# A change to a kernel

A Trainium2 kernel in Tile. Each change is traced through the code before it is run; then its result is given, and at the end why.

## The inputs

From the reference program:

~~~python
D_MODEL = 1024
BATCH = 1
SEQ = 2048
DEPTH = 1
GLA_HEADS = 4
GLA_DK = 64
GLA_DV = 128
GLA_QK_WIDTH = GLA_HEADS * GLA_DK
GLA_WIDTH = GLA_HEADS * GLA_DV
GATE_RANK = 16
GATE_NORMALIZER = 16.0
CHUNK = 64
CONV_WIDTH = D_MODEL // 2
CONV_GROUPS = 8
CONV_K = 3
MIX_WIDTH = GLA_WIDTH + CONV_WIDTH
D_FF = int(math.ceil(8 * D_MODEL / 3 / 256) * 256)
NORM_EPS = 1e-6
COL_Q = GLA_QK_WIDTH
COL_K = GLA_QK_WIDTH
COL_V = GLA_WIDTH
COL_G = GLA_WIDTH
COL_A = GATE_RANK
COL_CB = CONV_WIDTH
COL_CC = CONV_WIDTH
COL_CH = CONV_WIDTH
IN_COLS = COL_Q + COL_K + COL_V + COL_G + COL_A + COL_CB + COL_CC + COL_CH
kernel_name = "hymba_gla_shortconv_block"
_drawn_inputs = setup_inputs
def setup_inputs(seed: int = 0) -> dict:
    key = jax.random.key(seed)
    ks = jax.random.split(key, 16)
    f32 = jnp.float32
    n = lambda k, shape, scale: (jax.random.normal(k, shape, f32) * scale)
    return {
        "x": n(ks[0], (BATCH, SEQ, D_MODEL), 1.0),
        "norm1_g": 1.0 + n(ks[1], (DEPTH, D_MODEL), 0.02),
        "w_in": n(ks[2], (DEPTH, D_MODEL, IN_COLS), D_MODEL ** -0.5),
        "w_gate_up": n(ks[3], (DEPTH, GATE_RANK, GLA_QK_WIDTH), GATE_RANK ** -0.5),
        "b_gate": n(ks[4], (DEPTH, GLA_QK_WIDTH), 0.01),
        "gla_norm_g": 1.0 + n(ks[5], (DEPTH, GLA_DV), 0.02),
        "conv_w": n(ks[6], (DEPTH, CONV_K, CONV_WIDTH), CONV_K ** -0.5),
        "w_out": n(ks[7], (DEPTH, MIX_WIDTH, D_MODEL), MIX_WIDTH ** -0.5),
        "norm2_g": 1.0 + n(ks[8], (DEPTH, D_MODEL), 0.02),
        "w_ffn_gate": n(ks[9], (DEPTH, D_MODEL, D_FF), D_MODEL ** -0.5),
        "w_ffn_up": n(ks[10], (DEPTH, D_MODEL, D_FF), D_MODEL ** -0.5),
        "w_ffn_down": n(ks[11], (DEPTH, D_FF, D_MODEL), D_FF ** -0.5),
        "norm_f_g": 1.0 + n(ks[12], (D_MODEL,), 0.02),
    }
def setup_inputs(seed=0):
    import zlib
    import numpy as np
    out = dict(_drawn_inputs(seed))
    spreads = {}
    factors = {'b_gate': 8.0, 'gla_norm_g': 6.834, 'norm2_g': 4.98, 'norm_f_g': 2.887}
    for name, (base, spread) in spreads.items():
        noise = np.random.default_rng([zlib.crc32(name.encode()), seed]).standard_normal(out[name].shape)
        drawn = base * np.exp(spread * noise) if base else spread * noise
        out[name] = __import__('jax').numpy.asarray(drawn.astype(out[name].dtype))
    for name, factor in factors.items():
        out[name] = (out[name] * factor).astype(out[name].dtype)
    return out
~~~

## The kernel

This version passes the check below.

~~~python
from contextlib import ExitStack
from collections import deque
from itertools import chain
import concourse.bass as bass
import concourse.tile as tile
from concourse import mybir
from concourse._compat import with_exitstack
from concourse.masks import make_identity
F32 = mybir.dt.float32
F32R = mybir.dt.float32r
U32 = mybir.dt.uint32
AF = mybir.ActivationFunctionType
ALU = mybir.AluOpType
PSUM = bass.MemoryType.PSUM
DRAM = bass.MemoryType.DRAM
P = 128
D = 1024
SEQ = 2048
PB = 512
NB = SEQ // PB
KD = D // P
PT = PB // P
HEADS = 4
DFF = 2816
NF = DFF // P
GROUPS = (0, 2, 5, 8)
LAST_GROUP = GROUPS[-1]
EPS = 1e-6
PRODUCTS = [
    ("A11", "B11"), ("S1", "T1"), ("S2", "T2"), ("A12", "B21"),
    ("S3", "T3"), ("S4", "B22"), ("A22", "T4"),
]
LATER = ("B21", "T3", "B22", "T4")
C_G1, C_G2, C_GF, C_BG, C_GN, C_CW = 0, 8, 16, 24, 26, 27
N_SMALL = 39
@with_exitstack
def tile_hymba_block(ctx, tc, x, xt, win, wa, wgu, wout, wffn, wdown, wdown_first, small, out):
    nc = tc.nc
    act, dve, pool, pe = nc.scalar, nc.vector, nc.gpsimd, nc.tensor
    def pool_of(name, bufs, **kw):
        return ctx.enter_context(tc.tile_pool(name=name, bufs=bufs, **kw))
    const = pool_of("const", 1)
    opp = pool_of("opp", 28)
    rawp = pool_of("rawp", 2)
    wqp = pool_of("wqp", 4)
    tp = pool_of("tp", 9)
    tiny = pool_of("tiny", 2)
    ps = pool_of("ps", 8, space=PSUM)
    dram = pool_of("dram", 1, space=DRAM)
    mixing = ExitStack()
    mixer = mixing.enter_context(tc.tile_pool(name="mixer", bufs=1))
    mtiny = mixing.enter_context(tc.tile_pool(name="mtiny", bufs=2))
    bx = [mixing.enter_context(tc.tile_pool(name="bx", bufs=11)), None]
    ident = mixer.tile([P, P], F32, name="ident")
    make_identity(nc, ident)
    ones = const.tile([P, P], F32, name="ones")
    dve.memset(ones[:], 1.0)
    mask = mixer.tile([P, 2, P], F32, name="mask")
    dve.memset(mask[:], 1.0)
    pool.affine_select(
        out=mask[:], in_=mask[:], compare_op=ALU.is_ge, fill=0.0, base=0,
        pattern=[[0, 2], [1, P]], channel_multiplier=-1,
    )
    one_t = ones[:, 0:1]
    eps = const.tile([P, 1], F32, name="eps")
    dve.memset(eps[:], EPS)
    sml = const.tile([P, N_SMALL], F32, name="sml")
    nc.sync.dma_start(sml[:], small)
    wgu_sb = mixer.tile([P, 256], F32, name="wgu_sb")
    wa_sb = mixer.tile([P, (KD + 1) * 64], F32R, name="wa_sb")
    dve.memset(wa_sb[:, KD * 64 :].bitcast(F32), 0.0)
    scores = mixer.tile([P, HEADS, P], F32, name="scores")
    dve.memset(scores[:], 0.0)
    carry = mixer.tile([P, HEADS, P], F32, name="carry")
    dve.memset(carry[:], 0.0)
    state = [mixer.tile([P, P], F32, name=f"state{i}") for i in range(2)]
    halo = mixer.tile([P, 4, 2], F32, name="halo")
    dve.memset(halo[:], 0.0)
    def scratch(name, n):
        return [
            [dram.tile([P, PB], F32, name=f"{name}{b}_{i}") for i in range(n)] for b in range(NB)
        ]
    s_kq, s_d, s_v, s_g = scratch("sk", 4), scratch("sd", 2), scratch("sv", 4), scratch("sg", 4)
    s_x1 = scratch("sx", KD)
    s_mix = [[dram.tile([P, 2, PB], F32, name=f"sm{b}_{k}") for k in range(4)] for b in range(NB)]
    s_gla = [dram.tile([P, HEADS, 2, PB], F32, name=f"sgla{b}") for b in range(NB)]
    s_act = [
        [
            {
                n: dram.tile([P, 2, PB], F32, name=f"sa{half}_{m}_{n}")
                for n in ("B11", "B12", "B21", "B22", "T1", "T2", "T3", "T4")
            }
            for m in range(NF // 2)
        ]
        for half in range(2)
    ]
    s_h2 = {n: [dram.tile([P, PB], F32, name=f"sf{n}_{k}") for k in range(4)] for n in LATER}
    s_h2p = {
        n: [dram.tile([P, 2, PB], F32, name=f"sh{n}_{k}") for k in range(4)] for _, n in PRODUCTS
    }
    s_h1 = {
        n: [dram.tile([P, 2, PB], F32, name=f"si{n}_{k}") for k in range(4)] for _, n in PRODUCTS
    }
    s_rb = [dram.tile([P, PB], F32, name=f"srb{b}") for b in range(NB)]
    def col(c):
        return sml[:, c : c + 1]
    def bank(name="mm"):
        return ps.tile([P, PB], F32, name=name, tag="mm")
    def tt(name):
        return tp.tile([P, PB], F32, name=name, tag="t")
    def bt(name, shape=(P, PB)):
        return bx[0].tile(list(shape), F32, name=name, tag="b")
    def load(dst, src):
        return nc.sync.dma_start(dst, src)
    def store(dst, src):
        return nc.sync.dma_start(dst, src)
    last_hi, raw_loads = [], []
    def split(src, hi, lo):
        last_hi[:] = [act.activation(hi, src, AF.Copy)]
        return dve.tensor_tensor(lo, src, hi.bitcast(F32), ALU.subtract)
    def rsqrt(y, v, l, y0):
        act.activation(l, v, AF.Ln)
        act.activation(y0, l, AF.Exp, scale=-0.5)
        newton(y, v, l, y0)
    def newton(y, v, l, y0):
        dve.tensor_tensor(l, y0, y0, ALU.mult)
        dve.scalar_tensor_tensor(l, l, -0.5, v, ALU.mult, ALU.mult)
        dve.scalar_tensor_tensor(y, l, 1.5, y0, ALU.add, ALU.mult)
    def column_rstd(ssq, n, rb=None):
        rb = ssq if rb is None else rb
        tot = bank("tot")
        pe.matmul(tot[:], ones[:], ssq[:], start=True, stop=True)
        finish_rstd(rb, tot, n)
        return rb
    def finish_rstd(v, tot, n, rb=None):
        l, y0 = bt("l"), bt("y0")
        act.activation(l[:], tot[:], AF.Ln, bias=eps[:], scale=1.0 / n)
        act.activation(y0[:], l[:], AF.Exp, scale=-0.5)
        dve.tensor_scalar(v[:], tot[:], 1.0 / n, EPS, ALU.mult, ALU.add)
        newton((v if rb is None else rb)[:], v[:], l[:], y0[:])
    background = []
    pace, ahead, hurry = [0], [], []
    def step():
        while background:
            try:
                next(background[0])
                return
            except StopIteration:
                background.pop(0)
    def tick():
        pace[0] += 1
        if pace[0] % 2 == 0 or hurry:
            step()
        elif ahead and pace[0] % 4 == 1:
            next(ahead[0], None)
    def unhurried():
        hurry.clear()
        yield
    def drain_background(until=lambda: False):
        while background and not until():
            step()
    def split_op(src):
        o = opp.tile([P, 2, PB], F32R, name="op", tag="op")
        split(src, o[:, 0, :], o[:, 1, :])
        return o
    def no_operands():
        return {b: [] for _, b in PRODUCTS}
    def combine(src, g, rb, put):
        order = [kj for k in range(4) for kj in ((k, 0), (k, 1), (k + 4, 1), (k + 4, 0))]
        ahead = deque()
        def fetch():
            if order:
                k, j = order.pop(0)
                h = bt("h")
                load(h[:], src(k, j))
                ahead.append((k, j, h))
        def quad():
            k, j, h = ahead.popleft()
            fetch()
            return scaled(col(g + k), rb[j], h)
        fetch()
        fetch()
        for k in range(4):
            b11 = quad()
            put("B11", k, b11)
            yield
            b12, t1 = quad(), bt("t1")
            pool.tensor_tensor(t1[:], b12[:], b11[:], ALU.subtract)
            put("T1", k, t1)
            yield
            b22 = quad()
            pool.tensor_tensor(t1[:], b22[:], t1[:], ALU.subtract)
            put("T2", k, t1)
            yield
            pool.tensor_tensor(b12[:], b22[:], b12[:], ALU.subtract)
            put("T3", k, b12)
            yield
            b21 = quad()
            put("B21", k, b21)
            yield
            pool.tensor_tensor(t1[:], b21[:], t1[:], ALU.subtract)
            put("T4", k, t1)
            yield
            put("B22", k, b22)
            yield
    def build_first(quad, w, later):
        ops = {b: [] for _, b in PRODUCTS}
        h, o = {}, {}
        quarters = ("A11", "A12"), ("A21", "A22")
        los = []
        for j in range(2):
            for r in range(2):
                o[r, j] = bank()
            for k in range(KD):
                with ExitStack() as stack:
                    if len(los) > 1:
                        stack.enter_context(tc.issue_after(los[-2].ins))
                    h[k, j] = quad(k, j)
                x = opp.tile([P, 2, PB], F32R, name="op", tag="op")
                los.append(split(h[k, j][:], x[:, 0, :], x[:, 1, :]))
                if (j, k) == (0, 3):
                    rbs[1] = column_rstd(later, D)
                name = ("B11", "B12")[j] if k < 4 else ("B21", "B22")[j]
                ops.setdefault(name, []).append(x)
                c = slice(k % 4 * P, (k % 4 + 1) * P)
                for r in range(2):
                    q = w[quarters[r][k // 4]]
                    pe.matmul(o[r, j][:], q[:, 0, c], x[:, 0, :], start=k == 0, stop=False)
                    pe.matmul(o[r, j][:], q[:, 0, c], x[:, 1, :], start=False, stop=False)
                    pe.matmul(o[r, j][:], q[:, 1, c], x[:, 0, :], start=False, stop=k == KD - 1)
        for k in range(4):
            t1 = bt("t1")
            b11, b12, b21, b22 = h[k, 0], h[k, 1], h[k + 4, 0], h[k + 4, 1]
            for n, y, a, b in (
                ("T1", t1, b12, b11), ("T2", t1, b22, t1), ("T3", b12, b22, b12), ("T4", t1, b21, t1)
            ):
                pool.tensor_tensor(y[:], a[:], b[:], ALU.subtract)
                ops[n].append(split_op(y[:]))
        return ops, [(r, j, o[r, j], True) for j in range(2) for r in range(2)]
    def weight_quarter(src):
        n = src.shape[-1]
        h = wqp.tile([P, 2, PB], F32R, name="wq", tag="wq")[:, :, 0:n]
        split(src, h[:, 0, :], h[:, 1, :])
        return h
    def raw_weights(src):
        n = src.shape[-1]
        raw = rawp.tile([P, 4 * PB], F32, name="raw", tag="raw")[:, 0 : 4 * n]
        raw = raw.rearrange("p (a n) -> p a n", a=4)
        raw_loads.append(load(raw, src))
        return raw
    def unit_weights(src):
        raw = raw_weights(src)
        n = src.shape[-1]
        a11, a12, a22, a21 = [raw[:, i, :] for i in range(4)]
        s1 = rawp.tile([P, PB], F32, name="s1", tag="s1", bufs=1)[:, 0:n]
        w = {"A11": weight_quarter(a11)}
        pool.tensor_tensor(s1, a21, a22, ALU.add)
        pool.tensor_tensor(a21, a11, a21, ALU.subtract)
        pool.tensor_tensor(a11, s1, a11, ALU.subtract)
        w["S1"] = weight_quarter(s1)
        w["S2"] = weight_quarter(a11)
        w["A12"] = weight_quarter(a12)
        w["S3"] = weight_quarter(a21)
        pool.tensor_tensor(a12, a12, a11, ALU.subtract)
        w["S4"] = weight_quarter(a12)
        w["A22"] = weight_quarter(a22)
        return w
    def product_step(o, w, op, k, first):
        n = len(op)
        c = slice(k * P, (k + 1) * P)
        wh, wl = w[:, 0, c], w[:, 1, c]
        xh, xl = op[k][:, 0, :], op[k][:, 1, :]
        pe.matmul(o[:], wh, xh, start=first and k == 0, stop=False, skip_group_check=True)
        pe.matmul(o[:], wh, xl, start=False, stop=False, skip_group_check=True)
        return pe.matmul(o[:], wl, xh, start=False, stop=k == n - 1, skip_group_check=True)
    def unit(src, ops, into=None):
        w = unit_weights(src)
        def mul(i, o=None):
            first = o is None
            o = bank() if first else o
            n, m = PRODUCTS[i]
            for k in range(len(ops[m])):
                product_step(o, w[n], ops[m], k, first)
            tick()
            return o
        def copied(name, o, at):
            t = tt(name) if into is None else into[at]
            act.activation(t[:], o[:], AF.Copy)
            return t
        def plus(t, o):
            dve.tensor_tensor(t[:], o[:], t[:], ALU.add)
            return t
        oa = mul(0)
        c11 = copied("c11", oa, (0, 0))
        ob = mul(1)
        c22 = copied("c22", ob, (1, 1))
        mul(2, oa)
        c12 = copied("c12", oa, (0, 1))
        plus(c11, mul(3))
        mul(4, oa)
        plus(c22, oa)
        mul(5, ob)
        plus(c12, ob)
        mul(6, oa)
        if into is not None:
            copied("c21", oa, (1, 0))
        return [(0, 0, c11, False), (1, 1, c22, False), (0, 1, c12, False), (1, 0, oa, True)]
    def settled(c, in_psum):
        if not in_psum:
            return c
        s = tt("c11")
        act.activation(s[:], c[:], AF.Copy)
        return s
    last_silu = []
    def silu(c, in_psum):
        s = tt("sg") if in_psum else c
        last_silu[:] = [act.activation(s[:], c[:], AF.Silu)]
        return s
    rbs = {}
    def row_stats(b):
        ssq = mtiny.tile([P, PT, 2], F32, name="ssq", tag="ssq")
        for t in range(PT):
            for e in range(2):
                xn = bt("xn")
                r0 = b * PB + t * P
                load(xn[:], x[r0 : r0 + P, e * PB : (e + 1) * PB])
                act.activation(xn[:], xn[:], AF.Square, accum_out=ssq[:, t, e : e + 1])
            yield
        v, l, y0 = [mtiny.tile([P, PT], F32, name=n, tag=n) for n in ("msq", "rl", "ry")]
        dve.tensor_tensor(v[:], ssq[:, :, 0], ssq[:, :, 1], ALU.add)
        dve.tensor_scalar(v[:], v[:], 1.0 / D, EPS, ALU.mult, ALU.add)
        rsqrt(v[:], v[:], l[:], y0[:])
        rb_ps = bank("rb_ps")
        for t in range(PT):
            rep = mtiny.tile([P, P], F32, name="rep", tag="rep")
            dve.tensor_copy(rep[:], v[:, t : t + 1].to_broadcast([P, P]))
            pe.transpose(rb_ps[:, t * P : (t + 1) * P], rep[:], ident[:])
        rb = bt("rb2")
        act.activation(rb[:], rb_ps[:], AF.Copy)
        store(s_rb[b][:], rb[:])
    raws, first_weights, last_load = {}, {}, []
    def first_stats():
        for j in range(2):
            for k in range(KD):
                h = bt("h") if j else tt("h")
                raws[j, k] = h
                last_load[:] = [load(h[:], xt[j, :, k, :])]
            if j == 0:
                raw = raw_weights(win[0])
        ssq = [tiny.tile([P, PB], F32, name="rb2", tag="rb") for _ in range(2)]
        for j in range(2):
            for k in range(KD):
                if k == 0:
                    act.activation(ssq[j][:], raws[j, k][:], AF.Square)
                else:
                    q = opp.tile([P, 2, PB], F32, name="q", tag="op")
                    act.activation(q[:, 0, :], raws[j, k][:], AF.Square)
                    add = pool if j else dve
                    add.tensor_tensor(ssq[j][:], ssq[j][:], q[:, 0, :], ALU.add)
            if j == 0:
                rbs[0] = column_rstd(ssq[0], D)
                for n, i in (("A11", 0), ("A21", 3), ("A12", 1), ("A22", 2)):
                    first_weights[n] = weight_quarter(raw[:, i, :])
        return ssq[1]
    def scaled(g, rb, h):
        dve.scalar_tensor_tensor(h[:], h[:], g, rb[:], ALU.mult, ALU.mult)
        return h
    def gate_weights():
        raw = bt("wa", (P, KD, 32))
        load(raw[:], wa)
        w = wa_sb[:, 0 : KD * 64].rearrange("p (k e c) -> p k e c", e=2, c=32)
        split(raw[:], w[:, :, 0, :], w[:, :, 1, :])
        yield
    def build_h(later):
        def quad(k, j):
            return scaled(col(C_G1 + k), rbs[j], raws[j, k])
        return build_first(quad, first_weights, later)
    def h1_ahead():
        rb = []
        for j in range(2):
            r = tiny.tile([P, PB], F32, name="rb2", tag="rb")
            load(r[:], s_rb[2 + j][:])
            rb.append(r)
        def put(n, k, h):
            hi, lo = [bx[0].tile([P, PB], F32R, name=e, tag="b") for e in ("hi", "lo")]
            split(h[:], hi[:], lo[:])
            for e, y in enumerate((hi, lo)):
                store(s_h1[n][k][:, e, :], y[:].bitcast(F32))
        yield from combine(lambda k, j: xt[2 + j, :, k, :], C_G1, rb, put)
    def load_pairs(src):
        ops = no_operands()
        for _, n in PRODUCTS:
            ops[n] = [load_pair(p) for p in src[n]]
        return ops
    def load_pair(src):
        o = opp.tile([P, 2, PB], F32R, name="op", tag="op")
        load(o[:].bitcast(F32), src[:])
        return o
    def gate(half, ops):
        for j, names in enumerate((("B11", "B21"), ("B11", "T1", "B22"))):
            a = bank("a_ps")
            for i, n in enumerate(names):
                k0 = 4 if n in ("B21", "B22") else 0
                for k in range(4):
                    w = wa_sb[:, (k0 + k) * 64 : (k0 + k) * 64 + P]
                    for e in range(2):
                        pe.matmul(
                            a[:], w, ops[n][k][:, e, :], start=(i, k, e) == (0, 0, 0),
                            stop=i == len(names) - 1 and k == 3 and e == 1,
                            skip_group_check=True,
                        )
            a_sb = bt("a_sb")
            act.activation(a_sb[:], a[:], AF.Copy)
            yield
            yield from forget_gate(2 * half + j, a_sb)
    def forget_gate(b, a_sb):
        em, dn, el = [
            mtiny.tile([P, 2, PT], F32, name=n, tag=n, bufs=4) for n in ("em", "dn", "el")
        ]
        for i in range(2):
            z = bank("z")
            pe.matmul(
                z[:], wgu_sb[0:64, i * P : (i + 1) * P], a_sb[0:64, :], start=True, stop=True
            )
            bg = col(C_BG + i)
            t1, t2 = bt("g1"), bt("g2")
            act.activation(t1[:], z[:], AF.Abs, bias=bg)
            dve.tensor_scalar(t2[:], z[:], bg, 0.0, ALU.add, ALU.min)
            act.activation(t1[:], t1[:], AF.Exp, scale=-1.0)
            act.activation(t1[:], t1[:], AF.Ln, bias=one_t)
            dve.tensor_tensor(t2[:], t2[:], t1[:], ALU.subtract)
            for t in range(PT):
                s = slice(t * P, (t + 1) * P)
                dve.tensor_tensor_scan(t1[:, s], ones[:], t2[:, s], 0.0, ALU.mult, ALU.add)
            bs = t1.rearrange("p (a b) -> p a b", b=P)
            dd = t2.rearrange("p (a b) -> p a b", b=P)
            act.activation(em[:, i, :], bs[:, :, 63], AF.Exp, scale=1.0 / 16.0)
            dve.tensor_tensor(dd, bs, bs[:, :, 63:64].to_broadcast([P, PT, P]), ALU.subtract)
            act.activation(el[:, i, :], dd[:, :, P - 1], AF.Exp, scale=1.0 / 16.0)
            dve.tensor_tensor(dn[:, i, :], em[:, i, :], el[:, i, :], ALU.mult)
            store(s_d[b][i][:], t2[:])
            yield
        decays[b] = em, dn, el
    def in_proj(half, ops, first):
        def units():
            for u in range(12):
                with ExitStack() as stack:
                    if half == 0 and u == 1:
                        stack.enter_context(tc.issue_after(last_load[0].ins))
                    yield first if u == 0 and first else unit(win[u], ops)
        units = units()
        for dst, i0 in ((s_kq, 0), (s_kq, 2), (s_v, 0), (s_v, 2)):
            for r, j, c, p in next(units):
                store(dst[2 * half + j][i0 + r][:], settled(c, p)[:])
        for i0 in (0, 2):
            for r, j, c, p in next(units):
                store(s_g[2 * half + j][i0 + r][:], silu(c, p)[:])
        background.append(gla_half(half))
        for i0 in (0, 2):
            cc = {(r, j): settled(c, p) for r, j, c, p in next(units)}
            ch = {(r, j): c for r, j, c, _ in next(units)}
            for r in range(2):
                i = i0 + r
                for j in range(2):
                    s = tp.tile([P, PB + 2], F32, name="u", tag="t")
                    dve.tensor_tensor(s[:, 2:], ch[r, j][:], cc[r, j][:], ALU.mult)
                    dve.tensor_copy(s[:, 0:2], halo[:, i, :])
                    dve.tensor_copy(halo[:, i, :], s[:, PB : PB + 2])
                    y = cc[r, j]
                    dve.tensor_scalar(y[:], s[:, 0:PB], col(C_CW + i), None, ALU.mult)
                    for n in (1, 2):
                        dve.scalar_tensor_tensor(
                            y[:], s[:, n : n + PB], col(C_CW + 4 * n + i), y[:], ALU.mult, ALU.add
                        )
            for r, j, c, _ in next(units):
                y = cc[r, j]
                dve.tensor_tensor(y[:], c[:], y[:], ALU.mult)
                hi = tp.tile([P, PB], F32R, name="hi", tag="t")
                split(y[:], hi[:], y[:].bitcast(F32R))
                dst = s_mix[2 * half + j][i0 + r]
                store(dst[:, 0, :], hi[:].bitcast(F32))
                store(dst[:, 1, :], y[:])
    def gla_half(half):
        chunks = [(b, t) for b in (2 * half, 2 * half + 1) for t in range(PT)]
        with tc.issue_after(last_silu[0].ins):
            tables = act.preload_act_table_set("natural_log_exp_and_others")
        with tc.issue_after(tables.ins):
            nxt = gla_load(*chunks[0])
        o = None
        for n, (b, t) in enumerate(chunks):
            cur = nxt
            s = gla_scores(b, t, *cur)
            yield
            if o is not None:
                gla_finish(*chunks[n - 1], *o)
                yield
            if n + 1 < len(chunks):
                nxt = gla_load(*chunks[n + 1])
            o = gla_outputs(b, t, *s)
            yield
        gla_finish(b, t, *o)
        done.add((b, t))
        yield
    decays = {}
    done = set()
    def gla_load(b, t):
        s = slice(t * P, (t + 1) * P)
        kq, e, vt, g = [bt(n, (P, 4, P)) for n in ("kq", "ee", "vt", "gt")]
        for dst, src in ((kq, s_kq[b]), (e[:, 2:4, :], s_d[b]), (vt, s_v[b]), (g, s_g[b])):
            for i, r in enumerate(src):
                load(dst[:, i, :], r[:, s])
        act.activation(e[:, 0:2, :], e[:, 2:4, :], AF.Exp, scale=-1.0 / 16.0)
        act.activation(e[:, 2:4, :], e[:, 2:4, :], AF.Exp, scale=1.0 / 16.0)
        dve.tensor_tensor(kq[:, 0:2, :], kq[:, 0:2, :], e[:, 0:2, :], ALU.mult)
        dve.scalar_tensor_tensor(
            kq[:, 2:4, :], kq[:, 2:4, :], 0.125, e[:, 2:4, :], ALU.mult, ALU.mult
        )
        return kq, e, vt, g
    def gla_scores(b, t, kq, kt, v, g):
        sc = [ps.tile([P, 2, P], F32, name="sc", tag="mm") for _ in range(2)]
        for i in range(2):
            for e in range(2):
                r = slice(64 * e, 64 * e + 64)
                pe.matmul(sc[e][:, i, :], kq[r, i, :], kq[r, 2 + i, :], start=True, stop=True)
        smv = scores.rearrange("p (i e) c -> p e i c", e=2)
        for e in range(2):
            dve.copy_predicated(smv[:, e], mask[:].bitcast(U32), sc[e][:])
        kt_ps = ps.tile([P, 2, P], F32, name="kt_ps", tag="mm")
        for i in range(2):
            pe.transpose(kt_ps[:, i, :], kq[:, i, :], ident[:])
        v_ps = ps.tile([P, HEADS, P], F32, name="v_ps", tag="mm")
        for h in range(HEADS):
            pe.transpose(v_ps[:, h, :], v[:, h, :], ident[:])
        act.activation(kt[:, 0:2, :], kt_ps[:], AF.Copy)
        act.activation(v[:], v_ps[:], AF.Copy)
        if b or t:
            em = decays[b][0]
            for h in range(HEADS):
                i, r = h // 2, slice(64 * (h % 2), 64 * (h % 2) + 64)
                act.activation(carry[r, h, :], state[i][r, :], AF.Copy, scale=em[r, i, t : t + 1])
        return kq, kt, v, g
    def gla_outputs(b, t, kq, kt, v, g):
        first = b == 0 and t == 0
        _, dn, el = decays[b]
        o = ps.tile([P, HEADS, P], F32, name="o_ps", tag="mm")
        for h in range(HEADS):
            pe.matmul(o[:, h, :], scores[:, h, :], v[:, h, :], start=True, stop=first)
            if not first:
                pe.matmul(o[:, h, :], kq[:, 2 + h // 2, :], carry[:, h, :], start=False, stop=True)
        if b < NB - 1 or t < PT - 1:
            kv = ps.tile([P, 2, P], F32, name="kv", tag="mm")
            for i in range(2):
                for e in range(2):
                    pe.matmul(
                        kv[64 * e : 64 * e + 64, i, :], kt[:, i, 64 * e : 64 * e + 64],
                        v[:, 2 * i + e, :], start=True, stop=True,
                    )
            for i in range(2):
                last = el[:, i, t : t + 1]
                if first:
                    dve.tensor_scalar(state[i][:], kv[:, i, :], last, None, ALU.mult)
                else:
                    kvs = mtiny.tile([P, P], F32, name="kvs", tag="kvs")
                    dve.tensor_scalar(kvs[:], kv[:, i, :], last, None, ALU.mult)
                    dve.scalar_tensor_tensor(
                        state[i][:], state[i][:], dn[:, i, t : t + 1], kvs[:], ALU.mult, ALU.add
                    )
        ssq, l, y0 = [mtiny.tile([P, HEADS], F32, name=n, tag=n) for n in ("hsq", "hl", "hy")]
        sq = mtiny.tile([P, P], F32, name="sq", tag="rep")
        for h in range(HEADS):
            act.activation(sq[:], o[:, h, :], AF.Square, accum_out=ssq[:, h : h + 1])
        dve.tensor_scalar(ssq[:], ssq[:], 1.0 / P, EPS, ALU.mult, ALU.add)
        rsqrt(ssq[:], ssq[:], l[:], y0[:])
        osb = bt("osb", (P, HEADS, P))
        rs = ssq[:].rearrange("p (h c) -> p h c", c=1).to_broadcast([P, HEADS, P])
        dve.tensor_tensor(osb[:], o[:], rs, ALU.mult)
        return osb, g
    def gla_finish(b, t, osb, g):
        ot = ps.tile([P, HEADS, P], F32, name="ot", tag="mm")
        for h in range(HEADS):
            pe.transpose(ot[:, h, :], osb[:, h, :], ident[:])
        dve.scalar_tensor_tensor(osb[:], ot[:], col(C_GN), g[:], ALU.mult, ALU.mult)
        split(osb[:], g[:].bitcast(F32R), osb[:].bitcast(F32R))
        for e, y in enumerate((g, osb)):
            store(s_gla[b][:, :, e, t * P : (t + 1) * P], y[:])
    def plain_weights(src, n):
        raw = rawp.tile([P, 4, PB], F32, name="raw", tag="raw")
        load(raw[:, 0:n, :], src)
        for i in range(n):
            h = weight_quarter(raw[:, i, :])
            for k in range(4):
                yield h[:, 0, k * P : (k + 1) * P], h[:, 1, k * P : (k + 1) * P]
    def sum_squares(ssq, y, first):
        if first:
            act.activation(ssq[:], y, AF.Square)
        else:
            q = tt("q")
            act.activation(q[:], y, AF.Square)
            pool.tensor_tensor(ssq[:], ssq[:], q[:], ALU.add)
    def build_mix(half):
        def pair(b, k):
            return load_pair(s_gla[b][:, k] if k < HEADS else s_mix[b][k - HEADS])
        return [[pair(2 * half + j, k) for j in range(2)] for k in range(KD)]
    def out_proj(half, ops, ahead=None, rest=None):
        ssq = []
        ws = chain.from_iterable(plain_weights(wout[u], 4) for u in range(4))
        for d0 in range(0, KD, 2):
            o = {(e, j): bank() for e in range(2) for j in range(2)}
            for k in range(KD):
                for e in range(2):
                    wh, wl = next(ws)
                    for j in range(2):
                        m = ops[k][j]
                        pe.matmul(o[e, j][:], wh, m[:, 0, :], start=k == 0, stop=False)
                        pe.matmul(o[e, j][:], wh, m[:, 1, :], start=False, stop=False)
                    for j in range(2):
                        pe.matmul(
                            o[e, j][:], wl, ops[k][j][:, 0, :], start=False, stop=k == KD - 1
                        )
                if k == 3:
                    ys = {}
                    for e in range(2):
                        for j in range(2):
                            ys[e, j] = tt("y")
                            load(ys[e, j][:], xt[2 * half + j, :, d0 + e, :])
                if half:
                    for _ in range(1 if d0 == KD - 2 else 2):
                        next(rest if d0 == KD - 2 else ahead, None)
                tick()
            if d0 == 0:
                ssq += [
                    tiny.tile([P, PB], F32, name=f"ssx{j}", tag=f"ssx{j}", bufs=1)
                    for j in range(2)
                ]
            for e in range(2):
                for j in range(2):
                    b, dt = 2 * half + j, d0 + e
                    y = ys[e, j]
                    dve.tensor_tensor(y[:], y[:], o[e, j][:], ALU.add)
                    store(s_x1[b][dt][:], y[:])
                    sum_squares(ssq[j], y[:], dt == 0)
        return ssq
    def h2_first(ssq, ops):
        for _ in range(6):
            yield
        rb = []
        for j in range(2):
            rb.append(tiny.tile([P, PB], F32, name="rb2", tag="rb"))
            column_rstd(ssq[j], D, rb[j])
            yield
        def put(n, k, h):
            if n in LATER:
                store(s_h2[n][k][:], h[:])
            else:
                ops[n].append(split_op(h[:]))
        yield from combine(lambda k, j: s_x1[j][k][:], C_G2, rb, put)
    def h2_rest(ops):
        hs = deque()
        order = [(n, k) for n in LATER for k in range(4)]
        def fetch():
            if order:
                n, k = order.pop(0)
                h = bt("h")
                load(h[:], s_h2[n][k][:])
                hs.append((n, h))
        for _ in range(4):
            fetch()
        while hs:
            for _ in range(2):
                n, h = hs.popleft()
                ops[n].append(split_op(h[:]))
                fetch()
            yield
    def h2_ahead(ssq):
        rb = []
        for j in range(2):
            for _ in range(2):
                yield
            rb.append(column_rstd(ssq[j], D))
        def put(n, k, h):
            store_split(s_h2p[n][k], h)
        yield from combine(lambda k, j: s_x1[2 + j][k][:], C_G2, rb, put)
    def load_h2():
        ops, loads = no_operands(), raw_loads[-2]
        for _, n in PRODUCTS:
            for k in range(4):
                o = opp.tile([P, 2, PB], F32R, name="op", tag="op")
                with tc.issue_after(loads.ins):
                    load(o[:].bitcast(F32), s_h2p[n][k][:])
                ops[n].append(o)
        return ops
    def ffn_up(half, ops):
        for m in range(NF // 2):
            us = unit(wffn[2 * m], ops)
            sg = {(r, j): silu(c, p) for r, j, c, p in us}
            for r, j, c, _ in unit(wffn[2 * m + 1], ops):
                s = sg[r, j]
                dve.tensor_tensor(s[:], c[:], s[:], ALU.mult)
            b11, b12, b21, b22 = [sg[r, j] for r in range(2) for j in range(2)]
            t1, t2, t3, t4 = [bt(n) for n in ("t1", "t2", "t3", "t4")]
            for y, p, q in ((t1, b12, b11), (t2, b22, t1), (t3, b22, b12), (t4, b21, t2)):
                pool.tensor_tensor(y[:], p[:], q[:], ALU.subtract)
            values = [("B11", b11), ("B21", b21), ("B22", b22)]
            if half == 1 and m >= LAST_GROUP:
                values.append(("B12", b12))
            values += [("T1", t1), ("T2", t2), ("T3", t3), ("T4", t4)]
            background.insert(0, split_later(s_act[half][m], values))
    def split_later(dst, values):
        for n, y in values:
            store_split(dst[n], y)
            yield
    def store_split(dst, y):
        o = bx[1].tile([P, 2, PB], F32R, name="so", tag="so")
        split(y[:], o[:, 0, :], o[:, 1, :])
        store(dst[:], o[:].bitcast(F32))
    def act_op(half, m, n):
        o = opp.tile([P, 2, PB], F32R, name="op", tag="op")
        load(o[:].bitcast(F32), s_act[half][m][n][:])
        return o
    def ffn_down(half):
        y = {}
        for u, m0 in enumerate(GROUPS):
            ms = range(m0, m0 + (3 if u else 2))
            last = m0 == LAST_GROUP
            if last:
                drain_background()
            ops = {n: [act_op(half, m, n) for m in ms] for _, n in PRODUCTS}
            if last and half:
                begun = set()
                ssq = [
                    tiny.tile([P, PB], F32, name=f"ssx{j}", tag=f"ssx{j}", bufs=1) for j in range(2)
                ]
            for d0 in range(0, KD, 2):
                src = wdown[4 * u - 4 + d0 // 2] if u else wdown_first[d0 // 2]
                if u == 0:
                    for d in (d0, d0 + 1):
                        if d < KD - 1:
                            pair = opp.tile([P, 2, PB], F32, name="y", tag="op")
                        for j in range(2):
                            y[d, j] = pair[:, j, :] if d < KD - 1 else bt("y")[:]
                    unit(src, ops, {(r, j): y[d0 + r, j] for r in range(2) for j in range(2)})
                    continue
                xs = []
                if u < 3:
                    for d in (d0, d0 + 1):
                        xs.append((y[d, u - 1], bt("x1")))
                        load(xs[-1][1][:], s_x1[2 * half + u - 1][d][:])
                if last and half and d0 == KD - 2:
                    last_unit(src, ops, [act_op(half, m, "B12") for m in ms], y, ssq)
                    break
                for r, j, c, p in unit(src, ops):
                    yy = y[d0 + r, j]
                    eng = dve if p or last and half and r != j else pool
                    eng.tensor_tensor(yy, c[:], yy, ALU.add)
                    if last and half:
                        sum_squares(ssq[j], yy, j not in begun)
                        begun.add(j)
                    elif last:
                        store(s_x1[2 * half + j][d0 + r][:], yy)
                for yy, x1 in xs:
                    pool.tensor_tensor(yy, x1[:], yy, ALU.add)
        if half == 0:
            background.append(finish_later(half))
    def finish_later(half):
        for j in range(2):
            ssq = tiny.tile([P, PB], F32, name="ssx0", tag="ssx0", bufs=1)
            for d in range(KD):
                y = bt("y")
                load(y[:], s_x1[2 * half + j][d][:])
                yield
                sum_squares(ssq, y[:], d == 0)
            yield
            rb = column_rstd(ssq, D)
            for d in range(KD):
                y = bt("y")
                load(y[:], s_x1[2 * half + j][d][:])
                yield
                dve.scalar_tensor_tensor(y[:], y[:], col(C_GF + d), rb[:], ALU.mult, ALU.mult)
                store(out[2 * half + j, :, d, :], y[:])
    def last_unit(src, ops, b12, y, ssq):
        raw = raw_weights(src)
        w = [weight_quarter(raw[:, i, :]) for i in (0, 1, 3, 2)]
        columns = (ops["B11"], ops["B21"]), (b12, ops["B22"])
        with tc.issue_after(last_hi[0].ins):
            act.preload_act_table_set("natural_log_exp_and_others")
        def gain(d, j):
            act.activation(y[d, j], y[d, j], AF.Copy, scale=col(C_GF + d))
        def norm(j, q):
            tot, rb = bank("tot"), bank("rb")
            pe.matmul(tot[:], ones[:], ssq[j][:], start=True, stop=False)
            pe.matmul(tot[:], ones[:], q[:], start=False, stop=True)
            finish_rstd(ssq[j], tot, D, rb)
            act.activation(ssq[j][:], rb[:], AF.Copy)
            return rb
        def scale(j, rb):
            for d in range(KD):
                eng, by = (pool, ssq[j]) if d in (2, 5) else (dve, rb)
                eng.tensor_tensor(y[d, j], y[d, j], by[:], ALU.mult)
                store(out[2 + j, :, d, :], y[d, j])
        for d in range(KD - 2):
            for j in range(2):
                gain(d, j)
        q, rbs = {}, []
        for j in range(2):
            for r in range(2):
                o = bank()
                with ExitStack() as stack:
                    if j or r:
                        stack.enter_context(tc.issue_after(done.ins))
                    for i in range(2):
                        for k in range(len(b12)):
                            done = product_step(o, w[2 * r + i], columns[j][i], k, i == 0)
                yy = y[KD - 2 + r, j]
                dve.tensor_tensor(yy, o[:], yy, ALU.add)
                q[j] = tt("q")
                act.activation(q[j][:], yy, AF.Square)
                gain(KD - 2 + r, j)
                if not r:
                    pool.tensor_tensor(ssq[j][:], ssq[j][:], q[j][:], ALU.add)
                if j and not r:
                    rbs.append(norm(0, q[0]))
        rbs.append(norm(1, q[1]))
        for j in range(2):
            scale(j, rbs[j])
    act.preload_act_table_set("natural_log_exp_and_others")
    later = first_stats()
    load(wgu_sb[:], wgu)
    ops, first = build_h(later)
    hurry.append(True)
    background.extend(
        [gate_weights(), gate(0, ops), row_stats(2), row_stats(3), unhurried(), h1_ahead()]
    )
    in_proj(0, ops, first)
    drain_background(lambda: len(background) < 2)
    ops = load_pairs(s_h1)
    background.append(gate(1, ops))
    in_proj(1, ops, None)
    drain_background(lambda: (1, PT - 1) in done)
    ssq = out_proj(0, build_mix(0))
    drain_background(lambda: (3, PT - 1) in done)
    h2 = no_operands()
    ssq = out_proj(1, build_mix(1), h2_first(ssq, h2), h2_rest(h2))
    ahead.append(h2_ahead(ssq))
    mixing.close()
    bx[:] = [
        ctx.enter_context(tc.tile_pool(name=n, bufs=bufs, reuse_waits="tile"))
        for n, bufs in (("fx", 11), ("fo", 3))
    ]
    for half in range(2):
        ffn_up(half, load_h2() if half else h2)
        ffn_down(half)
    drain_background()
_INS = ["x", "xt", "win", "wa", "wgu", "wout", "wffn", "wdown", "wdown_first", "small"]
_OUTS = [((NB, P, KD, PB), "float32")]
def _layout(i):
    import numpy as np
    c = np.ascontiguousarray
    x = np.asarray(i["x"])[0]
    w = np.asarray(i["w_in"])[0]
    q, k, v, g, a = 0, 256, 512, 1024, 1536
    cb, cc, ch = 1552, 2064, 2576
    def tiles(m, c0):
        return m[:, c0 : c0 + P].reshape(-1, P, P)
    def unit(m, c0, c1):
        t0, t1 = tiles(m, c0), tiles(m, c1)
        quads = [t0[:4], t0[4:], t1[4:], t1[:4]]
        return np.stack(quads).transpose(2, 0, 1, 3).reshape(P, 4, PB)
    win = [unit(w, s, s + P) for s in (k, q, v, v + 256, g, g + 256)]
    for i0 in (0, 256):
        win += [unit(w, s + i0, s + i0 + P) for s in (cc, ch, cb)]
    wa = np.zeros((P, KD, 32), w.dtype)
    wa[:, :, :16] = w[:, a : a + 16].reshape(KD, P, 16).transpose(1, 0, 2)
    wgu = np.zeros((4, 32, 256), w.dtype)
    wgu[:, :16] = np.asarray(i["w_gate_up"])[0]
    wg, wu = np.asarray(i["w_ffn_gate"])[0], np.asarray(i["w_ffn_up"])[0]
    ff = []
    for m in range(NF // 2):
        ff += [unit(s, 2 * m * P, (2 * m + 1) * P) for s in (wg, wu)]
    def stream(m, n, group):
        t = np.stack([tiles(m, d * P) for d in range(KD)])
        t = t.reshape(KD // group, group, -1, P, P).transpose(0, 2, 1, 3, 4).reshape(n, 16, P, P)
        return t.transpose(0, 2, 1, 3).reshape(n, P, 4, PB)
    wd = np.asarray(i["w_ffn_down"])[0]
    def down(m0, n):
        us = []
        for d0 in range(0, KD, 2):
            t0, t1 = [tiles(wd, (d0 + e) * P)[2 * m0 : 2 * (m0 + n)] for e in range(2)]
            us.append(np.stack([t0[0::2], t0[1::2], t1[1::2], t1[0::2]]))
        return np.stack(us).transpose(0, 3, 1, 2, 4).reshape(-1, P, 4, n * P)
    small = np.concatenate(
        [
            np.asarray(i["norm1_g"])[0].reshape(8, P),
            np.asarray(i["norm2_g"])[0].reshape(8, P),
            np.asarray(i["norm_f_g"]).reshape(8, P),
            np.asarray(i["b_gate"])[0].reshape(2, P),
            np.asarray(i["gla_norm_g"])[0].reshape(1, P),
            np.asarray(i["conv_w"])[0].reshape(12, P),
        ]
    ).T
    return {
        "x": c(x),
        "xt": c(x.reshape(NB, PB, KD, P).transpose(0, 3, 2, 1)),
        "win": c(np.stack(win)),
        "wa": wa,
        "wgu": wgu.reshape(P, 256),
        "wout": c(stream(np.asarray(i["w_out"])[0], 4, 2)),
        "wffn": c(np.stack(ff)),
        "wdown": c(np.concatenate([down(m0, 3) for m0 in (2, 5, 8)])),
        "wdown_first": c(down(0, 2)),
        "small": c(small),
    }
def kernel(**inputs):
    import numpy as _np
    import concourse.bacc as _bacc
    import concourse.tile as _tile
    from concourse import mybir as _mybir
    from concourse.bass_utils import run_bass_kernel_spmd as _run
    nc = _bacc.Bacc("TRN2", target_bir_lowering=False, num_devices=1)
    given = _layout(inputs)
    arrays, args = {}, []
    for name in _INS:
        a = given[name]
        arrays[f"in_{name}_dram"] = a
        args.append(
            nc.dram_tensor(
                f"in_{name}_dram", a.shape, _mybir.dt.from_np(a.dtype), kind="ExternalInput"
            ).ap()
        )
    for i, (shape, dtype) in enumerate(_OUTS):
        dt = _mybir.dt.from_np(_np.dtype(dtype))
        args.append(nc.dram_tensor(f"out_{i}_dram", shape, dt, kind="ExternalOutput").ap())
    with _tile.TileContext(nc, schedule_with_timeline_sim=True) as tc:
        tile_hymba_block(tc, *args)
    r = _run(nc, [arrays], core_ids=[0])
    o = r.results[0]["out_0_dram"]
    return o.transpose(0, 3, 2, 1).reshape(1, SEQ, D)
~~~

## The check

Each version is built for the chip and then run in the instruction-level simulator with its race detector on. The run must end, and the outputs must be finite and agree with the reference within bounds. A version can fail by a data race, a semaphore race, a deadlock, NaN or inf, wrong values, a read of memory that it has not written, or a refusal by the build. The simulator fills memory that was never written with NaN and refuses most reads of bytes that still belong to an earlier tile. Tile gives a tile its slot at its first write; tiles of one tag take their slots in the order in which the code first writes them, while other ready work may be reordered; a deadlock over slots is found when the kernel is built.

## Change 1, to the kernel above

~~~diff
--- before.py
+++ after.py
@@ -83,6 +83,12 @@
     s_kq, s_d, s_v, s_g = scratch("sk", 4), scratch("sd", 2), scratch("sv", 4), scratch("sg", 4)
     s_x1 = scratch("sx", KD)
     s_mix = [[dram.tile([P, 2, PB], F32, name=f"sm{b}_{k}") for k in range(4)] for b in range(NB)]
+    s_val = [
+        [dram.tile([P, PB], F32, name=f"sw{b}_{k}") for k in range(KD)] for b in range(2)
+    ]
+    s_mixp = {
+        n: [dram.tile([P, 2, PB], F32, name=f"sy{n}_{k}") for k in range(4)] for _, n in PRODUCTS
+    }
     s_gla = [dram.tile([P, HEADS, 2, PB], F32, name=f"sgla{b}") for b in range(NB)]
     s_act = [
         [
@@ -139,7 +145,7 @@
         dve.tensor_scalar(v[:], tot[:], 1.0 / n, EPS, ALU.mult, ALU.add)
         newton((v if rb is None else rb)[:], v[:], l[:], y0[:])
     background = []
-    pace, ahead, hurry = [0], [], []
+    pace, ahead, hurry, often = [0], [], [], []
     def step():
         while background:
             try:
@@ -151,7 +157,7 @@
         pace[0] += 1
         if pace[0] % 2 == 0 or hurry:
             step()
-        elif ahead and pace[0] % 4 == 1:
+        elif ahead and (pace[0] % 4 == 1 or often):
             next(ahead[0], None)
     def unhurried():
         hurry.clear()
@@ -238,9 +244,12 @@
                 ops[n].append(split_op(y[:]))
         return ops, [(r, j, o[r, j], True) for j in range(2) for r in range(2)]
     def weight_quarter(src):
-        n = src.shape[-1]
+        n = src.shape[-1] if len(src.shape) == 2 else PB
         h = wqp.tile([P, 2, PB], F32R, name="wq", tag="wq")[:, :, 0:n]
-        split(src, h[:, 0, :], h[:, 1, :])
+        hi, lo = h[:, 0, :], h[:, 1, :]
+        if len(src.shape) == 3:
+            hi, lo = [y.rearrange("p (k c) -> p k c", c=P) for y in (hi, lo)]
+        split(src, hi, lo)
         return h
     def raw_weights(src):
         n = src.shape[-1]
@@ -248,11 +257,15 @@
         raw = raw.rearrange("p (a n) -> p a n", a=4)
         raw_loads.append(load(raw, src))
         return raw
-    def unit_weights(src):
+    def unit_weights(src, mixed=False):
         raw = raw_weights(src)
         n = src.shape[-1]
         a11, a12, a22, a21 = [raw[:, i, :] for i in range(4)]
         s1 = rawp.tile([P, PB], F32, name="s1", tag="s1", bufs=1)[:, 0:n]
+        if mixed:
+            tiles = raw.rearrange("p a n -> p (a n)").rearrange("p (i k e c) -> p i k e c", i=2, k=4, e=2)
+            a11, a12, a21, a22 = [tiles[:, i, :, e, :] for e in range(2) for i in range(2)]
+            s1 = s1.rearrange("p (k c) -> p k c", c=P)
         w = {"A11": weight_quarter(a11)}
         pool.tensor_tensor(s1, a21, a22, ALU.add)
         pool.tensor_tensor(a21, a11, a21, ALU.subtract)
@@ -273,8 +286,8 @@
         pe.matmul(o[:], wh, xh, start=first and k == 0, stop=False, skip_group_check=True)
         pe.matmul(o[:], wh, xl, start=False, stop=False, skip_group_check=True)
         return pe.matmul(o[:], wl, xh, start=False, stop=k == n - 1, skip_group_check=True)
-    def unit(src, ops, into=None):
-        w = unit_weights(src)
+    def unit(src, ops, into=None, mixed=False):
+        w = unit_weights(src, mixed)
         def mul(i, o=None):
             first = o is None
             o = bank() if first else o
@@ -475,6 +488,9 @@
             for r, j, c, _ in next(units):
                 y = cc[r, j]
                 dve.tensor_tensor(y[:], c[:], y[:], ALU.mult)
+                if half == 0:
+                    store(s_val[j][4 + i0 + r][:], y[:])
+                    continue
                 hi = tp.tile([P, PB], F32R, name="hi", tag="t")
                 split(y[:], hi[:], y[:].bitcast(F32R))
                 dst = s_mix[2 * half + j][i0 + r]
@@ -493,6 +509,7 @@
             yield
             if o is not None:
                 gla_finish(*chunks[n - 1], *o)
+                done.add(chunks[n - 1])
                 yield
             if n + 1 < len(chunks):
                 nxt = gla_load(*chunks[n + 1])
@@ -580,9 +597,52 @@
         for h in range(HEADS):
             pe.transpose(ot[:, h, :], osb[:, h, :], ident[:])
         dve.scalar_tensor_tensor(osb[:], ot[:], col(C_GN), g[:], ALU.mult, ALU.mult)
+        if b < 2:
+            for h in range(HEADS):
+                store(s_val[b][h][:, t * P : (t + 1) * P], osb[:, h, :])
+            return
         split(osb[:], g[:].bitcast(F32R), osb[:].bitcast(F32R))
         for e, y in enumerate((g, osb)):
             store(s_gla[b][:, :, e, t * P : (t + 1) * P], y[:])
+    def mix_ahead():
+        def put(n, k, h):
+            hi, lo = [bx[0].tile([P, PB], F32R, name=e, tag="b") for e in ("hi", "lo")]
+            split(h[:], hi[:], lo[:])
+            for e, y in enumerate((hi, lo)):
+                store(s_mixp[n][k][:, e, :], y[:].bitcast(F32))
+        def fetch(j, k):
+            h = bt("h")
+            load(h[:], s_val[j][k][:])
+            return h
+        for n, j, k0 in (("B21", 0, 4), ("B22", 1, 4), ("B11", 0, 0)):
+            while n == "B11" and (0, PT - 1) not in done:
+                yield
+            h = fetch(j, k0)
+            yield
+            for k in range(4):
+                cur = h
+                if k < 3:
+                    h = fetch(j, k0 + k + 1)
+                put(n, k, cur)
+                yield
+        while (1, PT - 1) not in done:
+            yield
+        for k in range(4):
+            b11, b12 = fetch(0, k), fetch(1, k)
+            yield
+            b22, b21, t1 = fetch(1, 4 + k), fetch(0, 4 + k), bt("t1")
+            pool.tensor_tensor(t1[:], b12[:], b11[:], ALU.subtract)
+            put("T1", k, t1)
+            yield
+            pool.tensor_tensor(t1[:], b22[:], t1[:], ALU.subtract)
+            put("T2", k, t1)
+            yield
+            pool.tensor_tensor(b12[:], b22[:], b12[:], ALU.subtract)
+            put("T3", k, b12)
+            yield
+            pool.tensor_tensor(t1[:], b21[:], t1[:], ALU.subtract)
+            put("T4", k, t1)
+            yield
     def plain_weights(src, n):
         raw = rawp.tile([P, 4, PB], F32, name="raw", tag="raw")
         load(raw[:, 0:n, :], src)
@@ -601,6 +661,22 @@
         def pair(b, k):
             return load_pair(s_gla[b][:, k] if k < HEADS else s_mix[b][k - HEADS])
         return [[pair(2 * half + j, k) for j in range(2)] for k in range(KD)]
+    def out_first(ops):
+        ssq = [tiny.tile([P, PB], F32, name=f"ssx{j}", tag=f"ssx{j}", bufs=1) for j in range(2)]
+        begun = set()
+        for d0 in range(0, KD, 2):
+            ys = {}
+            for e in range(2):
+                for j in range(2):
+                    ys[e, j] = tt("y")
+                    load(ys[e, j][:], xt[j, :, d0 + e, :])
+            for e, j, c, p in unit(wout[d0 // 2], ops, mixed=True):
+                y = ys[e, j]
+                (dve if p else pool).tensor_tensor(y[:], y[:], c[:], ALU.add)
+                store(s_x1[j][d0 + e][:], y[:])
+                sum_squares(ssq[j], y[:], j not in begun)
+                begun.add(j)
+        return ssq
     def out_proj(half, ops, ahead=None, rest=None):
         ssq = []
         ws = chain.from_iterable(plain_weights(wout[u], 4) for u in range(4))
@@ -834,9 +910,14 @@
     drain_background(lambda: len(background) < 2)
     ops = load_pairs(s_h1)
     background.append(gate(1, ops))
+    ahead.append(mix_ahead())
+    often.append(True)
     in_proj(1, ops, None)
     drain_background(lambda: (1, PT - 1) in done)
-    ssq = out_proj(0, build_mix(0))
+    for _ in ahead.pop():
+        pass
+    often.clear()
+    ssq = out_first(load_pairs(s_mixp))
     drain_background(lambda: (3, PT - 1) in done)
     h2 = no_operands()
     ssq = out_proj(1, build_mix(1), h2_first(ssq, h2), h2_rest(h2))
~~~

### Trace

1. The diff in order.
 - New DRAM tiles: `s_val` (2 x 8 of `[P, PB]`, names `sw*`) and `s_mixp` (7 x 4 of `[P, 2, PB]`, names `sy*`).
 - `tick` advances `ahead[0]` on every odd pace when `often` is filled.
 - `weight_quarter` accepts 3-D sources; `unit_weights`/`unit` gain `mixed`.
 - `in_proj(0)` stores the conv product unsplit into `s_val[j][4 + i0 + r]`.
 - `gla_half` adds each finished chunk to `done`; `gla_finish` for `b < 2` stores `osb` per head.
 - `mix_ahead` (tag `b`, 11 slots) builds the seven operand sets.
 - `out_first` (tags `t`, `ssx0`, `ssx1`) replaces `out_proj(0, ...)`.
 - The driver pushes and drains the generator.

2. Weight layout. `stream(m, 4, 2)` gives t as (d, k, P, P), reshaped to (4, 2, 8, P, P) and transposed to (4, k=8, e=2, ...), so flat block index is 2k+e. The view `"p (i k e c) -> p i k e c"` with i=2, k=4, e=2 leaves c = 2048/16 = 128, and the block index is 8i+2k+e, which agrees with real k = 4i+k. The comprehension runs e outer, i inner: (i0,e0), (i1,e0), (i0,e1), (i1,e1), assigned to `a11, a12, a21, a22`. Row is output tile e, column is the k half. That is the convention of `unit` in `_layout` (t0[:4], t0[4:], t1[4:], t1[:4]).

3. Shapes in the split. `src` is `[P, 4, 128]`; `hi` and `lo` are `[P, 512]` halves viewed as `(k c)`. `product_step` slices `w[:, 0, k*P:(k+1)*P]`, block k. `s1` is viewed `[P, 4, 128]` as well, so each Pool operation has equal shapes, all in SBUF. Overwrites: `a21` is replaced after `s1` read it; `a11` after its own quarter and the `a21` subtraction; S4 = A12 - S2 follows. The sequence is the old one on other views.

4. Operand algebra. `combine` makes T1 = B12-B11, T2 = B22-T1, T3 = B22-B12, T4 = B21-T2. In `mix_ahead`, t1 = b12-b11; t1 = b22-t1; b12 = b22-b12; t1 = b21-t1, with t1 holding T2 at that point. B21 comes from `(0, 4)`, B22 from `(1, 4)`, B11 from `(0, 0)`. All seven names of `PRODUCTS` are put for k = 0..3, so `load_pairs(s_mixp)` reads nothing unwritten, provided the generator ends.

5. Are the `s_val` sources written first? Rows 4..7 for j = 0, 1 are stored by `in_proj(0)` at i0 = 0 and 2, r = 0, 1, all traced before the generator is pushed. Rows 0..3 of block 0 need chunks (0,0)..(0,3); `done.add(chunks[n - 1])` follows `gla_finish`, and the loop tests `(0, PT - 1)`. Block 1 waits for `(1, 3)`, added only after the last finish. Each store covers `t * P : (t + 1) * P`, 4 x 128 = 512 columns. Tile orders the load behind these stores.

6. Does the earlier `done` growth release a drain too soon? The drains test `(1, 3)` and `(3, 3)`, the last chunks of each half; n-1 never reaches the last one. Unaffected.

7. Pace. `in_proj(0)` ticks 11 x 7 = 77 times. With `hurry`, 16 steps pass (1 + 6 + 4 + 4 + 1); of ticks 17..77 thirty are even: 28 for `h1_ahead`, 2 for `gla_half(0)`. `in_proj(1)` has 84 ticks: odd local ticks step the background, even local ones advance the mix. `gla_half` has 2 + 21 + 1 = 24 yields, so (1,3) is done at local tick 43; (0,3) at step 13, local tick 21. Mix calls 1..10 do B21 and B22, 11..15 B11, 16..21 idle, 22..41 the four k groups of five calls (ticks 44..82). `gate(1)` takes ticks 45..55, and `gla_half(1)` begins at tick 57.

8. Could tag `b` run out of its 11 slots? While `gla_half(0)` runs, the mix keeps one `h` across a yield. GLA's peak is cur 4 + nxt 4 + osb = 9, giving 10; at a mix call GLA holds 6 and the mix 4, again 10. During the last phase it is tighter. At tick 59 (GLA loads and outputs) the mix stands after T2 of k=1, with b12, b22, b21, t1 kept: textually 13. At tick 77 it stands after T1 of k=3: again 13.

9. Is 13 a cycle? A slot is freed by the last access, not by the yield. After T2 has been split, `b12 = b22 - b12` and `t1 = b21 - t1` need no new slot, so they are ready and release b22 and b21: two remain at tick 59. At tick 77, after T1, `t1 = b22 - t1` and then `b12 = b22 - b12` are ready, releasing b22: three remain (b12, b21, t1). The four loads of nxt then want 3 + 4 + 4 = 11, which fits. For osb, the score, transpose, output and `kv` products of cur need PSUM but no `b` slot, and release kq, kt and v before osb's first write. The PSUM tiles traced before them have consumers that use other tags, existing tiles, or `b` tiles whose first write stands before the blocked load in the code, so none waits on the blocked load. No cycle, though this relies on later ready Pool work overtaking a blocked load.

10. Ticks 65 and 71: two tiles are held, 9 + 2 = 11 even in text order. `gate(1)` needs 3 beside at most 7 of the mix.

11. Generator end. `drain_background` finds (1,3) already present; `for _ in ahead.pop()` finishes the remainder with no idle loop. `ahead` is empty afterwards, and `h2_ahead` is appended later as index 0.

12. `out_first` slots. Tag `t`: ys 4, c11/c22/c12 3, one q: 8 of 9. Tag `op`: 28 pairs for 28 slots; the s_h1 operands' last readers are `in_proj(1)` and `gate(1)`, which ended at step 28. `build_mix(1)` then takes 16 as the products retire. The 28 ticks give 14 steps, enough for the 10 left in `gla_half(1)`.

13. Sums of squares. Unit order is (0,0), (1,1), (0,1), (1,0); `begun` makes (0,0) and (1,1) the initialising squares for j = 0 and 1, others add. `ssx0`/`ssx1` have one slot: `out_proj(1)` first writes it after the k loop of d0 = 0, where 16 `next(ahead)` calls have passed the six empty yields and both `column_rstd` reads. No cycle.

14. Engine legality. `(dve if p else pool)` sends PSUM's `oa` to VectorE; the other three are `tt` copies. The Trainium skill's PSUM page says GpSimd cannot touch PSUM, and this respects it. Accumulation groups in `unit` are the same on the same banks, with the first matmul starting each group.

15. Residual and values. `load(ys, xt[j, :, d0 + e, :])` with b = j for half 0, stored to `s_x1[j][d0 + e]`, which `h2_first` reads. A split three-term Winograd product stays near fp32 accuracy. Square and Copy are in every table set, as the Trainium skill's ScalarE page states.

16. Unused `s_gla[0..1]`, `s_mix[0..1]` are no longer written, and they are not read, since `build_mix` is only called with half 1.

17. Weighing: no fault was found. The riskiest new access is the held b12/b22/b21/t1 set beside GLA's nine tiles; it is closed by `pool.tensor_tensor(b12[:], b22[:], b12[:], ALU.subtract)` needing no fresh slot. Should that reasoning fail, a slot deadlock at build would be met first. The forecast is a pass.

Verdict before the run: it passes the check (chance of passing: 82 in 100).

### Result

The version passed the check. It also gave the right result on a Trainium2 chip.

## Why change 1 passed

A near version read memory that it had not written, or went out of bounds:

~~~text
RuntimeError: Attempt to read data for sbuf tensor ssx1_6111 (id: 849) accessed memory that's uninitialized
~~~

From that version to this one:

~~~diff
--- before.py
+++ after.py
@@ -664,4 +664,5 @@
     def out_first(ops):
         ssq = [tiny.tile([P, PB], F32, name=f"ssx{j}", tag=f"ssx{j}", bufs=1) for j in range(2)]
+        begun = set()
         for d0 in range(0, KD, 2):
             ys = {}
@@ -674,5 +675,6 @@
                 (dve if p else pool).tensor_tensor(y[:], y[:], c[:], ALU.add)
                 store(s_x1[j][d0 + e][:], y[:])
-                sum_squares(ssq[j], y[:], d0 + e == 0)
+                sum_squares(ssq[j], y[:], j not in begun)
+                begun.add(j)
         return ssq
     def out_proj(half, ops, ahead=None, rest=None):
@@ -913,7 +915,5 @@
     in_proj(1, ops, None)
     drain_background(lambda: (1, PT - 1) in done)
-    print("LEFT",len(done));z=[]
     for _ in ahead.pop():
-        print("L")
         pass
     often.clear()
~~~

`out_first` starts each sum of squares inside `for e, j, c, p in unit(...)`, and `unit` returns the pairs (0, 0), (1, 1), (0, 1), (1, 0). With d0 = 0, the first visit to j = 1 is therefore at e = 1. The near version passed `d0 + e == 0`. That is true at (0, 0) and starts `ssx0`, but false at (1, 1), so `sum_squares` took its else branch and Pool read `ssx1` before any write. The message names that tensor, `ssx1_6111`. By the code, (0, 1) would afterwards have overwritten the sum and lost the e = 1 term; no run shows this.

`j not in begun` followed by `begun.add(j)` ties the start to the first visit of each column: (0, 0) starts `ssx0`, (1, 1) starts `ssx1`, and every other visit adds. The deciding rule is the check's own: a `tensor_tensor` may not read memory never written. The visiting order comes from the code.

The other delicate place is tag `b`. At local tick 59 the text order holds thirteen tiles against 11 slots. The subtractions after T2 need no new slot and let b22 and b21 go. The build found no slot deadlock, though the order it chose is not printed.

The trace in hindsight. Step 13 decided it: it walked the order (0,0), (1,1), (0,1), (1,0) and saw both columns initialised, the exact point where the near version broke. One false step: 15, "Square and Copy are in every table set, as the Trainium skill's ScalarE page states"; the page names copy among the fillers, with relu, identity and abs, but not Square. The tick counts in step 7 (77, 30, 24, 43, 22..41) recount correctly, as do 13, 13, 11 and 11 tiles in steps 8 to 10. Step 9 rested on a guess about the scheduler; the pass shows no deadlock but not the order. Step 15 asserted the accuracy of the seven-product form without computing it; the check and the chip run settle it for these inputs.

To carry over. When a loop that accumulates is moved onto a helper that returns its pieces in its own order, list that order and confirm that the first visit to each accumulator is the one that initialises it.
